# A change to a kernel

A Trainium2 kernel in Tile. Each change is traced through the code before it is run; then its result is given, and at the end why.

## The inputs

From the reference program:

~~~python
D_MODEL = 1024
BATCH = 1
SEQ = 512
DEPTH = 2
N_A = DEPTH // 2
N_B = DEPTH - N_A
HEAD_DIM = 64
MEM_LEN = 256
N_MEM_HEADS = 4
MEM_WIDTH = N_MEM_HEADS * HEAD_DIM
MIX_WIDTH = D_MODEL - MEM_WIDTH
CONV_CH = MIX_WIDTH
CONV_WIDTH = 31
N_FOX_HEADS = MIX_WIDTH // HEAD_DIM
D_FF = 2816
FFN_CONV_WIDTH = 3
BLOCK_Q = 128
RMS_EPS = 1e-6
LN_EPS = 1e-5
GRID_W = 64
CHUNK = 128
Q_BLOCK = 128
D_A = D_MODEL // 2
H_A = 8
HD_A = D_A // H_A
D_B = D_MODEL // 2
H_B = D_B // HEAD_DIM
KV_HEADS = 2
Q_PER_KV = H_B // KV_HEADS
D_KV = KV_HEADS * HEAD_DIM
ROPE_AXIS_DIM = HEAD_DIM // 2
ROPE_THETA = 10000.0
EPS = 1e-6
SPLITS = (D_A, D_A, D_A, D_B, D_KV, D_KV, D_B)
D_IN = sum(SPLITS)
D_MIX = D_A + D_B
_drawn_inputs = setup_inputs
def setup_inputs(seed=0):
    out = dict(first_inputs(seed))
    for name, value in second_inputs(seed + 1).items():
        if name != "x":
            out[name + "_2"] = value
    return out
def setup_inputs(seed=0):
    import zlib
    import numpy as np
    out = dict(_drawn_inputs(seed))
    spreads = {}
    factors = {'ln_b': 2.724, 'g_mem': 6.029, 'ln_a_b_2': 3.948, 'q_norm_g_2': 8.0, 'k_norm_g_2': 8.0}
    for name, (base, spread) in spreads.items():
        noise = np.random.default_rng([zlib.crc32(name.encode()), seed]).standard_normal(out[name].shape)
        drawn = base * np.exp(spread * noise) if base else spread * noise
        out[name] = __import__('jax').numpy.asarray(drawn.astype(out[name].dtype))
    for name, factor in factors.items():
        out[name] = (out[name] * factor).astype(out[name].dtype)
    return out
~~~

## The kernel

This version passes the check below. Parts that the changes do not touch are left out, as marked.

~~~python
from collections import deque
from contextlib import ExitStack
import concourse.bass as bass
import concourse.tile as tile
from concourse import mybir
from concourse._compat import with_exitstack
F32 = mybir.dt.float32
F32R = mybir.dt.float32r
I32 = mybir.dt.int32
AF = mybir.ActivationFunctionType
ALU = mybir.AluOpType
AX = mybir.AxisListType
ENG = mybir.EngineType
S = 512
D = 1024
KD = 8
MEM = 256
DFF = 2816
NP = DFF // 128
CH = 768
TAPS = 31
STEPS = 6
TAP0 = 4 * STEPS
NT = TAPS - TAP0
VW = S + 32
VAW = 256 + 12
RMS_EPS = 1e-6
LN_EPS = 1e-5
GROUPS = [list(range(0, 6)), list(range(6, 12)), list(range(12, 17)), list(range(17, 22))]
def ffn_steps():
    steps, todo = [], []
    for g, pairs in enumerate(GROUPS):
        for n, i in enumerate(pairs):
            steps.append(("pair", i))
            if n >= 1:
                steps += todo[:3]
                todo = todo[3:]
        steps += todo
        todo = [("down", g, m) for m in range(8)]
    return steps + todo
def weight_plan():
    plan = []
    def add(*names, cols=1024):
        plan.extend((n, cols) for n in names)
# ... lines 45 to 66 left out
    for l in range(2):
        add(f"bk{l}")
        add(*[f"bq{l}.{t}" for t in range(4)])
        add(*[f"bw{l}.{c}" for c in range(4)])
        add(f"bv{l}", f"bh{l}.0", f"bh{l}.1", f"bh{l}.2", f"ws{l}", f"bh{l}.3")
        add(*[f"bu{l}.{t}" for t in range(4)])
        add(*[f"bg{l}.{t}" for t in range(4)])
        add(*[f"bo{l}.{m}" for m in range(8)])
    offs, at = {}, 0
# ... lines 76 to 79 left out
PLAN, OFFS, WTOTAL = weight_plan()
ORDER = [n for n, _ in PLAN]
PCOLS = [
# ... lines 83 to 91 left out
PTOTAL = _at
OPB = 34
YB = 16
FOXS = (3,)
WRAW = 3
WLO = 3
WHI = 4
THB = 4
GF = 2
WARM = 16
VB = 3
SUBS = 4
@with_exitstack
def two_blocks_kernel(ctx: ExitStack, tc: tile.TileContext, xT, memT, wflat, params, ident_d, mask_d,
                      rope, sbrow, pgrow, out):
    nc = tc.nc
    V, A, G, T = nc.vector, nc.scalar, nc.gpsimd, nc.tensor
    gp = ctx.enter_context(tc.tile_pool(name="gp", bufs=1))
    pp = ctx.enter_context(tc.tile_pool(name="pp", bufs=1, space=bass.MemoryType.PSUM))
    def op(dt=F32R, n="op"):
        return gp.tile([128, 512], dt, tag="op", name=n, bufs=OPB)
    def ps(tag, bufs):
        return pp.tile([128, 512], F32, tag=tag, name=tag, bufs=bufs)
    def ps_mm():
        return ps("mm", 4)
    def ps_s():
        return ps("s", 2)
    def ps_t():
        return ps("t", 2)
    def small(shape, n, bufs=4):
        return gp.tile(shape, F32, tag=n, name=n, bufs=bufs)
    prm = gp.tile([128, PTOTAL], F32, name="prm")
    gmix = gp.tile([128, 16], F32, name="gmix")
    ident = gp.tile([128, 128], F32, name="ident")
    identr = gp.tile([128, 128], F32R, name="identr")
    maskr = gp.tile([128, 128], F32R, name="maskr")
    mraw = op(F32, "mraw")[:, :128]
    ones = gp.tile([128, 128], F32, name="ones")
    onesr = gp.tile([128, 128], F32R, name="onesr")
    gfp = gp.tile([128, 8], F32, name="gfp")
    qg8 = gp.tile([128, 2], F32, name="qg8")
    x = [gp.tile([128, S], F32, name=f"x{k}") for k in range(KD)]
    def P(name, i=0, w=1):
        if name == "g_mix":
            return gmix[:, i:i + w]
        o = POFF[name][0] + i
        return prm[:, o:o + w]
    def tt(o, a, b, f):
        V.tensor_tensor(out=o, in0=a, in1=b, op=f)
    def stt(o, a, s, b, f0, f1):
        V.scalar_tensor_tensor(out=o, in0=a, scalar=s, in1=b, op0=f0, op1=f1)
    def ts(o, a, s1, f0, s2=None, f1=None):
        if f1 is None:
            V.tensor_scalar(out=o, in0=a, scalar1=s1, scalar2=None, op0=f0)
        else:
            V.tensor_scalar(out=o, in0=a, scalar1=s1, scalar2=s2, op0=f0, op1=f1)
    def act(o, a, f, **k):
        A.activation(out=o, in_=a, func=f, **k)
    def f32(ap):
        return ap.bitcast(F32)
    def mm(o, l, r, start, stop):
        T.matmul(out=o, lhsT=l, rhs=r, start=start, stop=stop)
    def mm3(o, lh, ll, rh, rl, start, stop):
        mm(o, lh, rh, start, False)
        mm(o, lh, rl, False, False)
        mm(o, ll, rh, False, stop)
# ... lines 158 to 160 left out
    def later(n, fn):
        delayed.append((clock[0] + n, fn))
    def tick():
        clock[0] += 1
        while delayed and min(d[0] for d in delayed) <= clock[0]:
            i = min(range(len(delayed)), key=lambda j: delayed[j][0])
            delayed.pop(i)[1]()
        if back:
            back.popleft()()
    def flush():
        while delayed:
            i = min(range(len(delayed)), key=lambda j: delayed[j][0])
            delayed.pop(i)[1]()
    def drain():
        while back or delayed:
            tick()
    def run(gen, n=None):
        for _ in gen:
            tick()
            if n is not None:
                n -= 1
                if n == 0:
                    return False
        return True
    def chain(gens):
        for g in gens:
            yield from g
    def split(src, hi, lo, n=0):
        A.copy(hi, src)
        if n:
            later(n, lambda: tt(lo, src, f32(hi), ALU.subtract))
        else:
            tt(lo, src, f32(hi), ALU.subtract)
    def split_scaled(src, s, hi, lo, n=0):
        act(hi, src, AF.Copy, scale=s)
        if n:
            later(n, lambda: stt(lo, src, s, f32(hi), ALU.mult, ALU.subtract))
        else:
            stt(lo, src, s, f32(hi), ALU.mult, ALU.subtract)
    wat = {"dma": 0, "split": 0}
    raws, parts = {}, {}
    def wdma_to(i):
        while wat["dma"] <= min(i, len(ORDER) - 1):
            n = wat["dma"]
            off, c = OFFS[ORDER[n]]
            raws[n] = gp.tile([128, 1024], F32, tag="wraw", name="wraw", bufs=WRAW)
            nc.sync.dma_start(out=raws[n][:, :c], in_=wflat[off:off + 128 * c].rearrange("(p c) -> p c", p=128))
            wat["dma"] += 1
    def wsplit_to(i):
        while wat["split"] <= min(i, len(ORDER) - 1):
            n = wat["split"]
            wdma_to(n)
            if ORDER[n][:2] in ("cd", "ws"):
                return
            c = OFFS[ORDER[n]][1]
            raw = raws.pop(n)
            hi = gp.tile([128, 1024], F32R, tag="whi", name="whi", bufs=WHI)
            lo = gp.tile([128, 1024], F32R, tag="wlo", name="wlo", bufs=WLO)
# ... lines 219 to 222 left out
    def raw_weights(name):
        i = ORDER.index(name)
        assert wat["split"] == i
        wdma_to(i + 2)
        wat["split"] += 1
        return raws.pop(i)
    def weights(name):
        i = ORDER.index(name)
        wsplit_to(i)
        return i, parts.pop(i)
    def mt(name, ops, evac, ks=None, ahead=2):
        i, (hi, lo) = weights(name)
        o = ps_mm()
        n = len(ops)
        w = ops[0][0].shape[-1]
        for e, k in enumerate(ks or range(n)):
            c = slice(k * 128, (k + 1) * 128)
            mm3(o[:, :w], hi[:, c], lo[:, c], ops[k][0], ops[k][1], e == 0, e == n - 1)
            if e == 1:
                wsplit_to(i + ahead)
            yield
        evac(o)
    def mts(names, ops, evacs):
        ws = []
        for n in names:
            i, w = weights(n)
            ws.append(w)
        os = [ps_mm() for _ in names]
        for k in range(KD):
            c = slice(k * 128, (k + 1) * 128)
            for (hi, lo), o in zip(ws, os):
                mm3(o, hi[:, c], lo[:, c], ops[k][0], ops[k][1], k == 0, k == KD - 1)
            yield
        wsplit_to(i + 2)
        for e, o in zip(evacs, os):
            e(o)
    def token_major(names, ops, width, per, evac, ahead=2):
        nb = ops[0][0].shape[-1] // 128
        os = [ps_mm() for _ in range(nb)]
        for c, n in enumerate(names):
            i, (hi, lo) = weights(n)
            for kk in range(min(per, KD - c * per)):
                k = c * per + kk
                w = slice(kk * width, (kk + 1) * width)
                for t in range(nb):
                    b = slice(t * 128, (t + 1) * 128)
                    mm3(os[t][:, :width], ops[k][0][:, b], ops[k][1][:, b], hi[:, w], lo[:, w],
                        k == 0, k == KD - 1)
                    if kk == 0 and t == 1:
                        wsplit_to(i + ahead)
                    yield
        for t in range(nb):
            evac(t, os[t])
    def token_blocks(names, ops, width, per, evac):
        ws = []
        for n in names:
            i, w = weights(n)
            ws.append(w)
        for t in range(ops[0][0].shape[-1] // 128):
            o = ps_mm()
            b = slice(t * 128, (t + 1) * 128)
            for k in range(KD):
                hi, lo = ws[k // per]
                w = slice(k % per * width, (k % per + 1) * width)
                mm3(o[:, :width], ops[k][0][:, b], ops[k][1][:, b], hi[:, w], lo[:, w], k == 0, k == KD - 1)
                if k % 2:
                    yield
# ... lines 290 to 292 left out
    def colsum(srcs, rhs, w=1):
        nb = srcs[0].shape[-1] // 128
        o = ps_t()
        ov = o[:, :nb * len(srcs) * w].rearrange("p (b s w) -> p b s w", b=nb, w=w)
        for s, src in enumerate(srcs):
            for b in range(nb):
                mm(ov[:, b, s, :], src[:, b * 128:(b + 1) * 128], rhs, True, True)
        return ov
    def rsqrt(o, v):
        n = v.shape[-1]
        i = gp.tile([128, 40], I32, tag="rsi", name="rsi", bufs=1)[:, :n]
        t = gp.tile([128, 40], F32, tag="rst", name="rst", bufs=1)[:, :n]
        ts(i, v.bitcast(I32), 1, ALU.logical_shift_right)
        ts(o.bitcast(I32), i, -1.0, ALU.mult, float(0x5F3759DF), ALU.add)
        for _ in range(3):
            tt(t, o, o, ALU.mult)
            stt(t, t, -0.5, v, ALU.mult, ALU.mult)
            stt(o, t, 1.5, o, ALU.add, ALU.mult)
    def spread_a(r, w=128):
        nb = r.shape[1]
        R = gp.tile([128, 4, 128], F32, tag="spread", name="spread", bufs=1)
        V.tensor_copy(R[:, :nb, :].rearrange("p b (g w) -> p b g w", w=w),
                      r.unsqueeze(3).to_broadcast([128, nb, 128 // w, w]))
        return R, nb
    def spread_b(Rn, dst):
        R, nb = Rn
        o = ps_t()
        for b in range(nb):
            T.transpose(out=o[:, b * 128:(b + 1) * 128], in_=R[:, b, :], identity=ident)
        A.copy(dst, o[:, :nb * 128])
    def rb_tile():
        return gp.tile([128, S], F32, tag="rb", name="rb", bufs=1)
    class Sq:
        def __init__(self, n=S, tag="ss"):
            self.ss = gp.tile([128, n], F32, tag=tag, name=tag, bufs=1)
            self.n = n
            self.first = True
        def add(self, src, n=0, **k):
            if self.first:
                act(self.ss, src, AF.Square, **k)
                self.first = False
                return
            q = gp.tile([128, S], F32, tag="sq", name="sq", bufs=2)[:, :self.n]
            act(q, src, AF.Square, **k)
            if n:
                later(n, lambda: tt(self.ss, self.ss, q, ALU.add))
            else:
                tt(self.ss, self.ss, q, ALU.add)
    class Norm:
        def __init__(self, sq, d=D, eps=RMS_EPS):
            self.sq, self.d, self.eps = sq, d, eps
        def a(self):
            c = colsum([self.sq.ss], ones[:, 0:1])[:, :, 0, 0]
            n = c.shape[-1]
            v = small([128, 4], "var")
            self.r = small([128, 4], "rs4")
            ts(v[:, :n], c, 1.0 / self.d, ALU.mult, self.eps, ALU.add)
            rsqrt(self.r[:, :n], v[:, :n])
            self.R = spread_a(self.r[:, :n].unsqueeze(2))
        def b(self, dst=None):
            self.rb = rb_tile() if dst is None else dst
            spread_b(self.R, self.rb)
    def feed(k, gname, gi, sq=None, h=None, n=0):
        h = h or (op(), op())
        split_scaled(x[k], P(gname, gi + k), h[0], h[1], n)
        if sq is not None:
            sq.add(x[k], n)
        return h
    def residual(hs, sq, gname, gi):
        def done(m, o):
            tt(x[m], x[m], o, ALU.add)
            hs.append(feed(m, gname, gi, sq, None, 1))
        return done
    HALVES = ((slice(0, 64), slice(64, 128)), (slice(64, 128), slice(0, 64)))
    def stack_hi(src, tiles, dup):
        for hh, (r, o) in enumerate(HALVES):
            t = tiles[2 * hh] if dup else tiles[hh]
            A.copy(t[r], src[r])
            if dup:
                A.copy(t[o], src[r])
    def stack_lo(src, tiles, dup):
        for hh, (r, o) in enumerate(HALVES):
            if dup:
                h, l = tiles[2 * hh], tiles[2 * hh + 1]
                tt(l[r], src[r], f32(h[r]), ALU.subtract)
                A.copy(l[o], f32(l[r]))
            else:
                t = tiles[hh]
                tt(t[o], src[r], f32(t[r]), ALU.subtract)
    class Pair:
        def __init__(self, wp, nks, value, mask, sink):
            self.wp, self.nks, self.value, self.mask, self.sink = wp, nks, value, mask, sink
            self.nj = nks[-1] // 128
            self.scale = None
        def begin(self):
            self.sums = small([128, 8], "sums", 3)
            self.p = [[None] * 4 for _ in range(2)]
            self.t, self.turned = [None] * 2, [None] * 2
        def scores(self, hh, i):
            nk = self.nks[i]
            self.s = ps_s()
            q = slice(i * 128, (i + 1) * 128)
            terms = self.terms[hh]
            for a, (st, mv) in enumerate(terms):
                mm(self.s[:, :nk], st[:, q], mv[:, :nk], a == 0, a == len(terms) - 1 and not self.mask)
            if self.mask:
                mm(self.s[:, nk - 128:nk], identr, maskr, False, True)
        def maxima(self, hh, i):
            self.nm = small([128, 1], "nmx")
            V.reduce_max(out=self.nm, in_=self.s[:, :self.nks[i]], axis=AX.X, negate=True)
            if self.scale:
                tt(self.nm, self.nm, self.scale(hh, i), ALU.mult)
        def exps(self, hh, i):
            nk = self.nks[i]
            p = self.wp.tile([128, nk], F32, tag=f"p{i}", name=f"p{i}", bufs=3)
            self.p[hh][i] = p
            c = 4 * hh + i
            act(p, self.s[:, :nk], AF.Exp, bias=self.nm, scale=self.scale(hh, i) if self.scale else 1.0,
                accum_out=self.sums[:, c:c + 1])
        def first(self, j):
            return next(i for i, nk in enumerate(self.nks) if nk > j * 128)
        def turn(self, hh, j):
            i0 = self.first(j)
            self.t[hh] = ps_t()
            for i in range(i0, 4):
                T.transpose(out=self.t[hh][:, (i - i0) * 128:(i - i0 + 1) * 128],
                            in_=self.p[hh][i][:, j * 128:(j + 1) * 128], identity=ident)
        def turn_out(self, hh, j):
            w = (4 - self.first(j)) * 128
            th = self.wp.tile([128, S], F32, tag="th", name="th", bufs=THB)[:, :w]
            if hh == 0:
                A.copy(th, self.t[hh][:, :w])
            else:
                V.tensor_copy(th, self.t[hh][:, :w])
            self.turned[hh] = th
        def product(self, j):
            if j == 0:
                self.o = ps_mm()
            v = self.value(j)
            i0 = self.first(j) * 128
            for hh, (r, _) in enumerate(HALVES):
                mm(self.o[r, i0:], v[:, r], self.turned[hh], j == 0, j == self.nj - 1)
        def sums_a(self):
            ri = small([128, 8], "rinv", 2)
            V.reciprocal(out=ri, in_=self.sums)
            self.R = spread_a(ri.rearrange("p (h b) -> p b h", h=2), 64)
        def sums_b(self):
            self.rb = self.wp.tile([128, S], F32, tag="arb", name="arb", bufs=1)
            spread_b(self.R, self.rb)
        def finish(self):
            on = self.wp.tile([128, S], F32, tag="on", name="on", bufs=1)
            tt(on, self.o, self.rb, ALU.mult)
            self.sink(on)
    def attention(pairs, fill):
        for n in range(len(pairs) + 1):
            a = pairs[n] if n < len(pairs) else None
            b = pairs[n - 1] if n else None
            if a:
                a.begin()
# ... lines 452 to 477 left out
    def mem_attention(wp, qs, ks, vs, outs, qd_tile):
        pairs = []
        for t in range(2):
            def value(j, t=t):
                c = slice(j * 256 + t * 128, j * 256 + (t + 1) * 128)
                return vs[:, c]
            def sink(on, t=t):
                outs[t] = (op(), op())
                split(on, outs[t][0], outs[t][1], 1)
            p = Pair(wp, [256] * 4, value, False, sink)
            def prep(p=p, t=t):
                qd = [qd_tile() for _ in range(4)]
                stack_hi(qs[t], qd, True)
                stack_lo(qs[t], qd, True)
                p.terms = [[(qd[2 * hh + a], ks[t][:, hh * 256:(hh + 1) * 256]) for a in range(2)]
                           for hh in range(2)]
# ... lines 494 to 497 left out
    wp0 = ln0.enter_context(tc.tile_pool(name="l0", bufs=1, reuse_waits="tile"))
    dp = ln0.enter_context(tc.tile_pool(name="dram", bufs=1, space=bass.MemoryType.DRAM))
    part = ExitStack()
    wp = part.enter_context(tc.tile_pool(name="l0a", bufs=1, reuse_waits="tile"))
# ... lines 502 to 506 left out
    wdma_to(1)
    for k in range(3, KD):
        nc.sync.dma_start(out=x[k], in_=xT[k * 128:(k + 1) * 128, :])
    nc.sync.dma_start(out=prm, in_=params)
# ... lines 511 to 523 left out
    mrb = wp0.tile([128, MEM], F32, name="mrb")
    def mem_feed(c):
        hi, lo = op(), op()
        for a in range(2):
            cs = slice(a * MEM, (a + 1) * MEM)
            m_sq.add(mem_raw[c][:, cs])
            split_scaled(mem_raw[c][:, cs], P("g_mem", 2 * c + a), hi[:, cs], lo[:, cs])
            mem_ops.append((hi[:, cs], lo[:, cs]))
# ... lines 532 to 536 left out
    def load(i):
        raws4[i] = wp0.tile([128, 4, VW - 4], F32, tag="vr", name="vr", bufs=3)
        for r in range(4):
            nc.gpsimd.dma_start(out=raws4[i][32 * r:32 * r + 32, :, :],
                                in_=parked[i].rearrange("(g c) n -> c g n", g=4)[:, :, r:r + VW - 4])
    def conv(i):
        w = raw_weights(f"cd.{i}")
        o = ps_mm()
        for t in range(STEPS):
            for g in range(4):
# ... lines 547 to 556 left out
    def last_taps(i, v):
        def tap(n):
            if n == 0:
                vc.append(op(F32, "vc"))
            y = vc[i]
            src, w = v[:, TAP0 + n:TAP0 + n + S], P("w_dw_a", i * NT + n)
            if n == 0:
                act(y, src, AF.Identity, scale=w, bias=P("b_dw_a", i))
            else:
                stt(y, src, w, y, ALU.mult, ALU.add)
        taps.extend([lambda n=n: tap(n) for n in range(NT)])
    centre = {}
    vq = Sq()
    def centre_c():
        centre["c"] = colsum([vc[0]], ones[:, 0:1])[:, :, 0, 0]
    def centre_a():
        mu = small([128, 4], "mu")
        ts(mu, centre["c"], 1.0 / 128, ALU.mult)
        centre["R"] = spread_a(mu.unsqueeze(2))
    def centre_b():
        centre["b"] = op(F32, "mub")
        spread_b(centre["R"], centre["b"])
    def centred(i):
        tt(vc[i], vc[i], centre["b"], ALU.subtract)
        if i == 0:
            moments(0)
    def moments(i):
        vq.add(vc[i])
        if i:
            tt(vs, vs if i > 1 else vc[0], vc[i], ALU.add)
    def gated(i, oa, og):
        v = wp0.tile([128, VW], F32, tag="v", name="v", bufs=VB)
        V.memset(v[:, :30], 0.0)
        V.memset(v[:, S + 30:], 0.0)
        g = wp0.tile([128, S], F32, tag="gg", name="gg", bufs=1)
        tt(g, og, norm.rb, ALU.mult)
        act(g, g, AF.Sigmoid, bias=P("b_glu", 6 + i))
        tt(v[:, 30:S + 30], oa, norm.rb, ALU.mult)
        stt(v[:, 30:S + 30], v[:, 30:S + 30], P("b_glu", i), g, ALU.add, ALU.mult)
        d = dp.tile([128, VW], F32, tag="vd", name="vd", bufs=6)
# ... lines 597 to 599 left out
        if i < 3:
            load(i)
    h, hold = [], [ps_mm(), ps_mm()]
    with tc.manual_schedule():
        warm = op(F32, "warm").bitcast(mybir.dt.bfloat16)[:, :S]
        V.memset(warm, 0.0)
        A.copy(small([128, 1], "ov"), warm[:, :1])
        o = ps_t()
        for _ in range(WARM):
# ... lines 609 to 613 left out
        wsplit_to(1)
        ws = [weights(n)[1] for n in ("ga.0", "gg.0")]
        order = [(0, 0), (0, 1), (1, 0), (0, 2), (1, 1)]
        for k in range(3, KD):
            order += [(0, k), (1, k - 1)]
        done = 0
        for m, k in order + [(1, KD - 1)]:
            c = slice(k * 128, (k + 1) * 128)
            mm3(hold[m], ws[m][0][:, c], ws[m][1][:, c], h[k][0], h[k][1], k == 0, k == KD - 1)
            if (m, k) in ((0, 6), (0, 7)):
                wsplit_to(k - 4)
            if m == 0:
                if k + 3 < KD:
                    h.append(feed(k + 3, "g_mix", 0))
                if k > 2:
                    for _ in range(2):
                        if done < KD:
                            sq.add(x[done])
                            done += 1
# ... lines 633 to 636 left out
        tt(gfp, P("g_final", 0, 8), P("pre_g", 0, 8), ALU.mult)
        ts(qg8, P("qn", 0, 2), 0.125, ALU.mult)
        wsplit_to(3)
    pause = [lambda: None] * 5
# ... lines 641 to 650 left out
    def gate(i):
        pair = []
        yield from mt(f"ga.{i}", h, pair.append)
        yield from mt(f"gg.{i}", h, pair.append)
        gated(i, *pair)
    with tc.manual_schedule():
        run(gate(1))
        run(gate(2))
    memk = [[], []]
    memv = [op(F32, "memv") for _ in range(2)]
    def mem_key(l):
        def evac(o):
            kf = wp0.tile([128, MEM], F32, tag="mkf", name="mkf", bufs=2)
            tt(kf, o[:, :MEM], mrb, ALU.mult)
            kt = op()
            memk[l].append(kt)
            t = [kt[:, :MEM], kt[:, MEM:]]
            later(28 * l, lambda: stack_hi(kf, t, False))
            later(28 * l + 1, lambda: stack_lo(kf, t, False))
        return evac
    def mem_value(l, ahead=2):
        def evac(t, o):
            cs = slice(t * 256, (t + 1) * 256)
            act(memv[l][:, cs], o[:, :256], AF.Copy, scale=m_norm.r[:, t:t + 1])
        return token_major([f"mv{l}.{c}" for c in range(2)], mem_ops, 256, 4, evac, ahead)
    def queries(to, alloc, nm):
        def evac(o):
            q = alloc()
            stt(q, o, 0.125, nm.rb, ALU.mult, ALU.mult)
            to.append(q)
        return evac
    qs = []
    to_q = queries(qs, lambda: wp0.tile([128, S], F32, tag="qm", name="qm", bufs=2), norm)
# ... lines 684 to 692 left out
    def fill(n, s):
        if n == 0 and s == 4:
            pairs[1].prep()
        if taps:
            taps.popleft()()
        run(gates, GF)
    attention(pairs, fill)
    for _ in gates:
# ... lines 701 to 704 left out
    with tc.manual_schedule():
        for i in range(6):
            if 1 <= i < 4:
                load(i + 2)
            if i == 5:
                drain()
                first = ORDER.index("mk1.0")
                back.extend([lambda: wsplit_to(first), lambda: wsplit_to(first + 1)])
                act(small([128, 1], "ov"), ones[:, :1], AF.Silu)
            run(conv(i))
        moments(5)
        keys = chain([mt(f"mk1.{t}", mem_ops, mem_key(1), None, 0) for t in range(2)])
        run(keys, 8)
        c = colsum([vs, vq.ss], ones[:, 0:1])[:, :, :, 0]
        dm, var, r = (small([128, 4], n) for n in ("mu", "var", "rs4"))
        ts(dm, c[:, :, 0], 1.0 / CH, ALU.mult)
        R = spread_a(dm.unsqueeze(2))
        ts(var, c[:, :, 1], 1.0 / CH, ALU.mult)
        m2 = small([128, 4], "m2", 1)
        tt(m2, dm, dm, ALU.mult)
        tt(var, var, m2, ALU.subtract)
        ts(var, var, 0.0, ALU.max, LN_EPS, ALU.add)
        rsqrt(r, var)
        dmb = op(F32, "dmb")
        spread_b(R, dmb)
        R = spread_a(r.unsqueeze(2))
        for i in range(SUBS):
            G.tensor_tensor(out=vc[i], in0=vc[i], in1=dmb, op=ALU.subtract)
        wsplit_to(first + 3)
        run(keys, 8)
# ... lines 735 to 740 left out
        def normed(i):
            if i >= SUBS:
                tt(vc[i], vc[i], dmb, ALU.subtract)
            stt(vc[i], vc[i], P("ln_g", i), lnb, ALU.mult, ALU.mult)
            act(vc[i], vc[i], AF.Silu, bias=P("ln_b", i))
            hl = op(), op()
            A.copy(hl[0], vc[i])
            mixed.append(hl)
        def normed_lo(i):
            hl = mixed[2 + i]
            tt(hl[1], vc[i], f32(hl[0]), ALU.subtract)
        wsplit_to(first + 4)
        normed(0)
# ... lines 754 to 768 left out
    def ffn(l, h, sq, done):
        with tc.tile_pool(name=f"ffn{l}", bufs=1, reuse_waits="tile") as wp:
            norm = Norm(sq)
            ops = {}
            ys = {}
            def half(i, hf, o):
                wn = ("ug", "uv")[hf]
                w = POFF["w_dw_f"][0] + (l * 44 + hf * NP + i) * 3
                u = wp.tile([128, S], F32, tag=wn, name=wn, bufs=2)
                y = wp.tile([128, S], F32, tag="y" + wn, name="y" + wn, bufs=2)
                tt(u, o, norm.rb, ALU.mult)
                act(y, u, AF.Copy, scale=prm[:, w + 2:w + 3])
                ys[i, hf] = y
                def taps():
                    stt(y[:, 1:], u[:, :S - 1], prm[:, w + 1:w + 2], y[:, 1:], ALU.mult, ALU.add)
                    stt(y[:, 2:], u[:, :S - 2], prm[:, w:w + 1], y[:, 2:], ALU.mult, ALU.add)
                    if hf == 0:
                        act(y, y, AF.Silu, bias=P("b_dw_f", l * 44 + i))
                        return
                    stt(y, y, P("b_dw_f", l * 44 + NP + i), ys[i, 0], ALU.add, ALU.mult)
                    ops[i] = [wp.tile([128, S], F32R, tag="yop", name="yop", bufs=YB) for _ in range(2)]
                    split(y, ops[i][0], ops[i][1], 1)
                later(2, taps)
            for step in ffn_steps():
                if step[0] == "down":
                    g, m = step[1:]
                    last = g == len(GROUPS) - 1
                    if last and m == 0:
                        flush()
                    run(mt(f"dn{l}.{g}.{m}", [ops[i] for i in GROUPS[g]],
                           lambda o: done(m, o) if last else tt(x[m], x[m], o, ALU.add)))
                    continue
                i = step[1]
                gate = mt(f"ug{l}.{i}", h, lambda o: half(i, 0, o))
                val = mt(f"uv{l}.{i}", h, lambda o: half(i, 1, o))
                if i == 0:
# ... lines 805 to 810 left out
                    half(i, 0, hold[0])
                else:
                    run(gate)
                run(val)
# ... lines 815 to 818 left out
    with tc.tile_pool(name="l1", bufs=1, reuse_waits="tile") as wp:
        norm = Norm(sq1)
        qs, hold = [], []
        to_q = queries(qs, lambda: wp.tile([128, S], F32, tag="qm", name="qm", bufs=2), norm)
# ... lines 823 to 830 left out
        Q = []
        to_Q = queries(Q, lambda: op(F32, "qf"), norm)
        def last_query():
            for k, _ in enumerate(mt("q.5", h, to_Q)):
                feed(k, "g_kv", 0, None, h[k], 1)
                yield
        qgen = chain([mt(f"q.{t}", h, to_Q) for t in range(5)] + [last_query()])
        def qd_tile():
            return wp.tile([128, S], F32R, tag="qd", name="qd", bufs=6)
# ... lines 840 to 842 left out
        def fill(n, s):
            if n == 0 and s == 4:
                pairs[1].prep()
            run(qgen, 2)
# ... lines 847 to 849 left out
        y = wp.tile([128, S], F32, tag="th", name="fy", bufs=THB)
        e = wp.tile([128, S], F32, tag="th", name="fe", bufs=THB)
        u = wp.tile([128, S], F32, tag="th", name="fu", bufs=THB)
        cum = wp.tile([128, S], F32, tag="th", name="fc", bufs=THB)
        ch = wp.tile([128, S], F32R, tag="p3", name="ch", bufs=3)
        st = wp.tile([128, S], F32, name="st")
        kx = [wp.tile([128, S], F32R, name=f"kx{i}") for i in range(4)]
        fr = gp.tile([128, 4, 128], F32, tag="spread", name="spread", bufs=1)
        V.memset(fr, 0.0)
        def gates():
            o = ps_t()
            for b in range(4):
                T.transpose(out=o[:, b * 128:(b + 1) * 128], in_=fr[:, b, :], identity=ident)
            ts(y, o, P("b_f"), ALU.add)
            stt(e, y, -1.0, y, ALU.mult, ALU.min)
            act(e, e, AF.Exp)
        def logs():
            ts(u, e, 1.0, ALU.add)
            stt(e, u, -1.0, e, ALU.add, ALU.subtract)
            act(u, u, AF.Ln)
        def sums():
            tt(u, u, e, ALU.subtract)
            stt(y, y, 0.0, u, ALU.min, ALU.subtract)
            V.memset(e, 1.0)
            V.tensor_tensor_scan(out=cum, data0=e, data1=y, initial=0.0, op0=ALU.mult, op1=ALU.add)
            A.copy(ch, cum)
            tt(cum, cum, f32(ch), ALU.subtract)
        def rows():
            for n, o in (("fq", st), ("fk", y)):
                ts(o, f32(ch), P(n, 1), ALU.mult, P(n, 0), ALU.add)
                stt(o, cum, P(n, 2), o, ALU.mult, ALU.add)
            for i, t in enumerate(kx):
                r = HALVES[i % 2][1]
                A.copy(t[r], y[r])
        val = [[None] * 2 for _ in range(3)]
        def value(c):
            def evac(t, o):
                if t % 2 == 0:
                    val[c][t // 2] = op(F32, "val")
                cs = slice((t % 2) * 256, (t % 2) * 256 + 256)
                act(val[c][t // 2][:, cs], o[:, :256], AF.Copy, scale=norm.r[:, t:t + 1])
                if c == 0:
                    ts(fr[:, t, :].rearrange("p (g w) -> p g w", w=16)[:, :, :12],
                       o[:, 256:VAW].unsqueeze(1).to_broadcast([128, 8, 12]), norm.r[:, t:t + 1], ALU.mult)
            return evac
# ... lines 895 to 900 left out
        K = []
        def key(o):
            kf = wp.tile([128, S], F32, tag="qm", name="kf", bufs=2)
            tt(kf, o, norm.rb, ALU.mult)
            K.append(kf)
# ... lines 906 to 910 left out
        def fox(p):
            def value(j):
                c = (j % 2) * 256 + (p % 2) * 128
                return val[p // 2][j // 2][:, c:c + 128]
            def sink(on):
                mixed.append((op(), op()))
                split(on, *mixed[-1], 1)
            pair = Pair(wp, [128, 256, 384, 512], value, True, sink)
            def prep():
                ks = [wp.tile([128, S], F32R, tag="ks", name="ks", bufs=4) for _ in range(2)]
# ... lines 921 to 932 left out
                for hh, (r, o) in enumerate(HALVES):
                    l = qd[2 * hh + 1]
                    tt(l[r], Q[p][r], f32(qd[2 * hh][r]), ALU.subtract)
                    G.tensor_scalar(out=l[o], in0=st[o], scalar1=P("onehot", 2 * p + hh)[o], scalar2=1.0,
                                    op0=ALU.mult, op1=ALU.mult)
# ... lines 938 to 942 left out
        for _ in pairs[0].prep():
# ... lines 944 to 949 left out
        def fill(n, s):
            p = n + 1
            if s == 0 and p < 6:
                nexts[p] = pairs[p].prep()
            if run(kgen, 2 if s in FOXS and n < 5 else 1):
                if n >= 5 and len(outk) < 6:
                    outk.append(next(ogen))
                tick()
            if p in nexts:
                next(nexts[p], None)
# ... lines 960 to 965 left out
    def final(m, o):
        tt(x[m], x[m], o, ALU.add)
        hl = (op(), op())
        split_scaled(x[m], gfp[:, m:m + 1], hl[0], hl[1], 1)
        sq1.add(x[m], 1)
        sq2.add(x[m], 2, scale=P("g_final", m))
        h.append(hl)
    ffn(1, hs, sq, final)
    class NormTwo:
        def a(self):
            c = colsum([sq1.ss, sq2.ss], ones[:, 0:1])[:, :, :, 0]
            v = small([128, 4], "var")
            rf = small([128, 4], "rs4")
            ts(v, c[:, :, 0], 1.0 / D, ALU.mult, RMS_EPS, ALU.add)
            rsqrt(rf, v)
            v = small([128, 4], "var")
            r = small([128, 4], "rs4")
            ts(v, c[:, :, 1], 1.0 / D, ALU.mult)
            tt(v, v, rf, ALU.mult)
            tt(v, v, rf, ALU.mult)
            ts(v, v, RMS_EPS, ALU.add)
            rsqrt(r, v)
            tt(r, r, rf, ALU.mult)
            self.r, self.rf = r, rf
            self.R = spread_a(r.unsqueeze(2))
        def b(self):
            self.rb = rb_tile()
            spread_b(self.R, self.rb)
            self.R = spread_a(self.rf.unsqueeze(2))
        def c(self):
            self.rbf = wp.tile([128, S], F32, name="rbf")
            spread_b(self.R, self.rbf)
    for l in range(2):
        with tc.tile_pool(name=f"b{l}", bufs=1, reuse_waits="tile") as wp:
            def work(tag, bufs=1, dt=F32):
                return wp.tile([128, S], dt, tag=tag, name=tag, bufs=bufs)
            cos, sin = work("cos"), work("sin")
            sbt = wp.tile([128, 4, 128], F32, name="sbt")
            nc.sync.dma_start(out=cos, in_=rope[:, :S])
            nc.sync.dma_start(out=sin, in_=rope[:, S:])
            nc.sync.dma_start(out=sbt, in_=sbrow[l].rearrange("p (t i) -> p t i", t=4))
            norm = NormTwo() if l == 0 else Norm(sq1)
            sqs, Qs, kd = [], [], []
            kraw = []
            def turned(qg, dst, dup):
                d = {}
                def s0():
                    d["sw"] = work("sw", 2)
                    V.stream_shuffle(out=d["sw"], in_=qg, mask=[(j + 16) % 32 for j in range(32)])
                def s1():
                    tt(qg, qg, cos, ALU.mult)
                    tt(d["sw"], d["sw"], sin, ALU.mult)
                def s2():
                    tt(qg, qg, d["sw"], ALU.add)
                    d["t"] = [op() for _ in range(4 if dup else 2)]
                    dst.append(d["t"])
                    stack_hi(qg, d["t"], dup)
                def s3():
                    stack_lo(qg, d["t"], dup)
                return [s0, s1, s2, s3]
            def squares(o):
                q = op(F32, "rsq")
                act(q, o, AF.Square)
                sqs.append(q)
            def key(o):
                raw = op(F32, "raw")
                act(raw, o, AF.Copy, scale=P("kn", l))
                squares(o)
                kraw.append(raw)
            def query(o):
                raw = op(F32, "raw")
                act(raw, o, AF.Copy, scale=qg8[:, l:l + 1])
                squares(o)
                back.extend(turned(raw, Qs, False))
            if l == 0:
# ... lines 1041 to 1043 left out
                for t in range(4):
# ... lines 1045 to 1047 left out
                    if t == 1:
                        norm.c()
            else:
                gen = mts([f"bk{l}", f"bq{l}.0", f"bq{l}.1"], h, [key, query, query])
                for k in range(KD + 1):
                    if k < KD:
                        update(k)
                    if k:
# ... lines 1056 to 1061 left out
                run(mt(f"bq{l}.3", h, query))
            fac = small([128, 4, 10], "fac", 1)
            fr = small([128, 4, 10], "fr", 1)
            def head_norms():
                c = colsum(sqs, P("sel", 0, 2), 2)
                r2 = small([128, 4], "r2", 1)
                tt(r2, norm.r, norm.r, ALU.mult)
                ts(fac, c.rearrange("p b s w -> p b (s w)"), 1.0 / 64, ALU.mult)
                tt(fac, fac, r2.unsqueeze(2).to_broadcast([128, 4, 10]), ALU.mult)
                ts(fac, fac, RMS_EPS, ALU.add)
                rsqrt(fr.rearrange("p b s -> p (b s)"), fac.rearrange("p b s -> p (b s)"))
                tt(fac, fr, norm.r.unsqueeze(2).to_broadcast([128, 4, 10]), ALU.mult)
            def key_scale():
                R = spread_a(fac[:, :, 0:2], 64)
                f = work("sw", 2)
                def s1():
                    spread_b(R, f)
                def s2():
                    tt(kraw[0], kraw[0], f, ALU.mult)
                return [s1, s2] + turned(kraw[0], kd, True)
            va = []
            mv4 = small([128, 4, 2], "mv4", 1)
            rv4 = small([128, 4], "rv4", 1)
            rs4 = small([128, 4], "rn4", 1)
            def gate_value(t, o):
                v = wp.tile([128, S], F32, tag=f"p{t}", name="va", bufs=3)
                va.append(v)
                act(v, o, AF.Copy, scale=norm.r[:, t:t + 1])
                def stats():
                    bs = small([128, 6], "bs")
                    V.bn_stats(out=bs, in_=v)
                    V.bn_aggr(out=mv4[:, t, :], in_=bs)
                back.append(stats)
            def gate_scale():
                ts(rv4, mv4[:, :, 1], RMS_EPS, ALU.add)
                rsqrt(rs4, rv4)
            def gate_norm(t):
                ts(va[t], va[t], mv4[:, t, 0:1], ALU.subtract, rs4[:, t:t + 1], ALU.mult)
            gen = token_major([f"bw{l}.{c}" for c in range(4)], h, 512, 2, gate_value)
            run(gen, 3)
# ... lines 1102 to 1107 left out
            def attn_value(o):
                vt = work("vt")
                tt(vt, o, norm.rb, ALU.mult)
                def turn():
                    o = ps_t()
                    for b in range(4):
                        T.transpose(out=o[:, b * 128:(b + 1) * 128], in_=vt[:, b * 128:(b + 1) * 128], identity=ident)
                    vv.append(op(F32, "vv"))
                    A.copy(vv[0], o)
                later(2, turn)
            run(mt(f"bv{l}", h, attn_value))
            gb = []
            def gate_b(o):
                g = op(F32, "gate")
                tt(g, o, norm.rb, ALU.mult)
                act(g, g, AF.Silu)
                gb.append(g)
            z = []
            def spatial():
                w = raw_weights(f"ws{l}")
                o = ps_mm()
                ov = o.rearrange("p (t i) -> p t i", t=4)
                for t in range(4):
                    for e, r in enumerate(HALVES[0]):
                        c = (2 * t + e) * 128
                        mm(ov[r, t, :], ones[:, :64], w[:, c:c + 128], True, True)
                for t in range(4):
                    stt(sbt[:, t, :], ov[:, t, :], P("lnb2", 4 * l + t), sbt[:, t, :], ALU.mult, ALU.add)
                yield
                for t in range(4):
                    z.append(op(F32, "z"))
                    o = ps_mm()
                    for cc in range(4):
                        for e, r in enumerate(HALVES[0]):
# ... lines 1142 to 1157 left out
            def gate_u(t):
                def evac(o):
                    u = work("u")
                    tt(u, o, norm.rb, ALU.mult)
                    tt(z[t], z[t], u, ALU.mult)
                return evac
            def gate_a(t):
                def evac(o):
                    g = work(f"g{t}") if t > 1 else work(("cos", "sin")[t])
                    tt(g, o, norm.rb, ALU.mult)
                    ga.append(g)
                return evac
            def finish_a(t):
                act(ga[t], ga[t], AF.Silu)
                tt(z[t], z[t], ga[t], ALU.mult)
                ya[t] = (op(), op())
                split(z[t], ya[t][0], ya[t][1], 1)
            pairs = []
            for t in range(4):
                def value(j):
                    cs = slice(j * 128, (j + 1) * 128)
                    return vv[0][:, cs]
                def sink(on, t=t):
                    tt(on, on, gb[t], ALU.mult)
                    yb[t] = (op(), op())
                    split(on, yb[t][0], yb[t][1], 1)
# ... lines 1184 to 1186 left out
                pairs.append(p)
            jobs = chain([mt(f"bu{l}.{t}", h, gate_u(t)) for t in range(4)]
                         + [mt(f"bg{l}.{t}", h, gate_a(t)) for t in range(4)])
            if l == 0:
                for k in range(KD):
                    back.append(lambda k=k: stt(x[k], x[k], P("g_final", k), norm.rbf, ALU.mult, ALU.mult))
            def fill(n, s):
                if run(jobs, 2):
                    tick()
                if n == 4 and s < 4:
                    if s == 0:
                        run(jobs)
                    finish_a(s)
            attention(pairs, fill)
            drain()
            kin = [4, 5, 6, 0, 1, 2, 3, 7]
            ops = ya + yb
            if l == 0:
                sq, sq1 = Sq(), Sq()
                og, h = [], []
                def out_tile(m):
                    def evac(o):
                        g = op(F32, "og")
                        sq.add(o, 1)
                        act(g, o, AF.Copy, scale=P("post_g", m))
                        og.append(g)
                    return evac
                for m in range(8):
                    run(mt(f"bo0.{m}", ops, out_tile(m), kin))
                flush()
                post = Norm(sq)
                post.a()
                post.b()
                def update(k):
                    tt(og[k], og[k], post.rb, ALU.mult)
                    tt(x[k], x[k], og[k], ALU.add)
                    h.append((op(), op()))
                    act(h[k][0], x[k], AF.Copy, scale=P("pre_g", 8 + k))
                def update_lo(k):
                    stt(h[k][1], x[k], P("pre_g", 8 + k), f32(h[k][0]), ALU.mult, ALU.subtract)
                    sq1.add(x[k])
                continue
            pg = [op(F32, "pg") for _ in range(2)]
            for hf in range(2):
                nc.sync.dma_start(out=pg[hf], in_=pgrow[:, hf * 512:(hf + 1) * 512])
            xt = [op(F32, "xt") for _ in range(8)]
            for t in range(4):
                for hf in range(2):
                    o = ps_t()
                    for k in range(4):
                        T.transpose(out=o[:, k * 128:(k + 1) * 128], in_=x[4 * hf + k][:, t * 128:(t + 1) * 128],
                                    identity=ident)
                    A.copy(xt[2 * t + hf], o)
            og = [[None] * 2 for _ in range(4)]
            osq = small([128, 8], "osq", 1)
            def out_half(hf, t, o):
                c = 2 * t + hf
                j = gp.tile([128, S], F32, tag="sq", name="sq", bufs=2)
                act(j, o, AF.Square, accum_out=osq[:, c:c + 1])
                og[t][hf] = op(F32, "og")
                tt(og[t][hf], o, pg[hf], ALU.mult)
            def out_rows(t):
                v, r = small([128, 1], "ov"), small([128, 1], "or")
                tt(v, osq[:, 2 * t:2 * t + 1], osq[:, 2 * t + 1:2 * t + 2], ALU.add)
                ts(v, v, 1.0 / D, ALU.mult, RMS_EPS, ALU.add)
                rsqrt(r, v)
                for hf in range(2):
                    g = og[t][hf]
                    stt(g, g, r, xt[2 * t + hf], ALU.mult, ALU.add)
                    nc.sync.dma_start(out=out[t * 128:(t + 1) * 128, hf * 512:(hf + 1) * 512], in_=g)
            ops = [ops[k] for k in kin]
            run(token_major([f"bo1.{c}" for c in range(4)], ops, 512, 2, lambda t, o: out_half(0, t, o)))
            ws = []
            for c in range(4):
                i = ORDER.index(f"bo1.{4 + c}")
                if i in parts:
                    hi, lo = parts.pop(i)
                    ws += [(hi[:, k * 512:(k + 1) * 512], lo[:, k * 512:(k + 1) * 512]) for k in range(2)]
                    continue
                wdma_to(i)
                raw = raws.pop(i)
                wdma_to(i + 2)
                for kk in range(2):
                    hl = op(), op()
                    split(raw[:, kk * 512:(kk + 1) * 512], hl[0], hl[1])
                    ws.append(hl)
            for t in range(4):
                b = slice(t * 128, (t + 1) * 128)
                o = ps_mm()
                for k in range(KD):
                    mm3(o, ops[k][0][:, b], ops[k][1][:, b], ws[k][0], ws[k][1], k == 0, k == KD - 1)
                out_half(1, t, o)
                out_rows(t)
def _layout(inputs):
    import numpy as np
    a = {k: np.asarray(v) for k, v in inputs.items()}
    def ktile(w):
        k, m = w.shape
        return w.reshape(k // 128, 128, m).transpose(1, 0, 2).reshape(128, -1)
    c = {}
    wm = a["w_mem_kv"]
    for l in range(2):
        for t in range(2):
            c[f"mk{l}.{t}"] = ktile(wm[l][:, t * 128:(t + 1) * 128])
            c[f"mv{l}.{t}"] = ktile(wm[l][t * 512:(t + 1) * 512, 256:])
    wa = a["w_in_a"][0]
    for i in range(6):
        c[f"ga.{i}"] = ktile(wa[:, i * 128:(i + 1) * 128])
        c[f"gg.{i}"] = ktile(wa[:, CH + i * 128:CH + (i + 1) * 128])
    wd = a["w_dw_a"][0, :TAP0].reshape(STEPS, 4, 6, 4, 32)
    diag = np.arange(32)
    for i in range(6):
        t = np.zeros((4, 32, STEPS, 4, 32), wa.dtype)
        t[:, diag, :, :, diag] = wd[:, :, i].transpose(3, 1, 0, 2)
        c[f"cd.{i}"] = t.reshape(128, 128 * STEPS)
    wb = a["w_in_b"][0]
    for t in range(2):
        c[f"qm0.{t}"] = ktile(wa[:, 2 * CH + t * 128:2 * CH + (t + 1) * 128])
        c[f"qm1.{t}"] = ktile(wb[:, CH + t * 128:CH + (t + 1) * 128])
    wk = a["w_kvf"]
    for t in range(6):
        c[f"q.{t}"] = ktile(wb[:, t * 128:(t + 1) * 128])
        c[f"k.{t}"] = ktile(wk[:, t * 128:(t + 1) * 128])
    wv = wk[:, CH:2 * CH]
    va = np.concatenate([wv[:, :256], wk[:, 2 * CH:]], axis=1)
    for i in range(3):
        c[f"va.{i}"] = ktile(va[i * 384:(i + 1) * 384])
    for i in range(2):
        c[f"vb.{i}"] = ktile(wv[i * 512:(i + 1) * 512, 256:512])
        c[f"vc.{i}"] = ktile(wv[i * 512:(i + 1) * 512, 512:])
    for l in range(2):
        wo = a["w_out"][l]
        wo = np.concatenate([wo[CH:], wo[:CH]], axis=0)
        for m in range(8):
            c[f"o{l}.{m}"] = ktile(wo[:, m * 128:(m + 1) * 128])
        wu, wd = a["w_up"][l], a["w_down"][l]
        for i in range(NP):
            c[f"ug{l}.{i}"] = ktile(wu[:, i * 128:(i + 1) * 128])
# ... lines 1325 to 1330 left out
    for l in range(2):
# ... lines 1332 to 1336 left out
        for t in range(4):
            s = slice(t * 128, (t + 1) * 128)
            c[f"bq{l}.{t}"], c[f"bg{l}.{t}"] = ktile(q[:, s]), ktile(ga[:, s])
            c[f"bh{l}.{t}"], c[f"bu{l}.{t}"] = ktile(gb[:, s]), ktile(u[:, s])
            c[f"bw{l}.{t}"] = ktile(va[t * 256:(t + 1) * 256])
        c[f"ws{l}"] = a["spatial_w_2"][l].transpose(2, 0, 1).reshape(128, 1024)
        wo = a["w_out_2"][l]
        wo = np.concatenate([wo[:512], wo[512:][perm]], axis=0)
        if l == 0:
            for m in range(8):
                c[f"bo0.{m}"] = ktile(wo[:, m * 128:(m + 1) * 128])
        else:
            wo = wo.reshape(8, 128, D)[[4, 5, 6, 0, 1, 2, 3, 7]].reshape(D, D)
            for m in range(8):
                q, hf = m % 4, m // 4
                c[f"bo1.{m}"] = ktile(wo[q * 256:(q + 1) * 256, hf * 512:(hf + 1) * 512])
    wflat = np.concatenate([c[n].reshape(-1) for n, _ in PLAN])
    def cols(v):
        return v.reshape(-1, 128).T
# ... lines 1356 to 1362 left out
    p["b_f"] = np.tile(np.concatenate([a["b_f"], np.zeros(4, f)]), 8)[:, None]
    p["fq"] = np.tile(np.repeat(np.array([[1, 0, 0], [1, 0, 0], [0, 1, 0], [0, 0, 1]], f), 16, axis=0), (2, 1))
    p["fk"] = np.tile(np.repeat(np.array([[0, -1, 0], [0, 0, -1], [1, 0, 0], [1, 0, 0]], f), 16, axis=0), (2, 1))
# ... lines 1366 to 1388 left out
def kernel(**inputs):
# ... lines 1390 to 1396 left out
    for name, v in _layout(inputs).items():
        v = _np.ascontiguousarray(v)
        arrays[f"in_{name}_dram"] = v
        args.append(nc.dram_tensor(f"in_{name}_dram", v.shape, _mybir.dt.from_np(v.dtype), kind="ExternalInput").ap())
    args.append(nc.dram_tensor("out_0_dram", (S, D), _mybir.dt.float32, kind="ExternalOutput").ap())
    with _tile.TileContext(nc) as tc:
        two_blocks_kernel(tc, *args)
    r = _run(nc, [arrays], core_ids=[0])
    return _np.ascontiguousarray(r.results[0]["out_0_dram"])[None]
~~~

## The check

Each version is built for the chip and then run in the instruction-level simulator with its race detector on. The run must end, and the outputs must be finite and agree with the reference within bounds. A version can fail by a data race, a semaphore race, a deadlock, NaN or inf, wrong values, a read of memory that it has not written, or a refusal by the build. The simulator fills memory that was never written with NaN and refuses most reads of bytes that still belong to an earlier tile. Tile gives a tile its slot at its first write; tiles of one tag take their slots in the order in which the code first writes them, while other ready work may be reordered; a deadlock over slots is found when the kernel is built. The race detector takes semaphore waits and drains, with what follows from them, as order. Queue order serves between TensorE's matmuls and transposes, except in the row-tile case below; on another engine it does not order a compute instruction's write after an earlier compute instruction's read, whatever the distance. It also counts as data races, when nothing orders them, two engines on one PSUM bank and 32-partition quadrant, reads included; two matmuls from different row tiles of one tiling mode into one bank and quadrant; and two Pool instructions in which different Q7 cores both read or both write the same 16 partitions, the cores being counted from each operand's start partition. A wait on an engine's compute instruction covers its earlier compute instructions. Most reads of SBUF or PSUM bytes last written under another tensor's name are refused, padding included.

## Change 1, to the kernel above

~~~diff
--- before.py
+++ after.py
@@ -1229,7 +1229,8 @@
             pg = [op(F32, "pg") for _ in range(2)]
             for hf in range(2):
                 nc.sync.dma_start(out=pg[hf], in_=pgrow[:, hf * 512:(hf + 1) * 512])
-            xt = [op(F32, "xt") for _ in range(8)]
+                ts(pg[hf], pg[hf], -1.0 / 8192, ALU.mult)
+            xt = [work(f"p{i % 4}", 3) for i in range(8)]
             for t in range(4):
                 for hf in range(2):
                     o = ps_t()
@@ -1243,13 +1244,18 @@
                 c = 2 * t + hf
                 j = gp.tile([128, S], F32, tag="sq", name="sq", bufs=2)
                 act(j, o, AF.Square, accum_out=osq[:, c:c + 1])
-                og[t][hf] = op(F32, "og")
+                og[t][hf] = work("sw", 2) if hf else op(F32, "og")
                 tt(og[t][hf], o, pg[hf], ALU.mult)
             def out_rows(t):
-                v, r = small([128, 1], "ov"), small([128, 1], "or")
-                tt(v, osq[:, 2 * t:2 * t + 1], osq[:, 2 * t + 1:2 * t + 2], ALU.add)
-                ts(v, v, 1.0 / D, ALU.mult, RMS_EPS, ALU.add)
-                rsqrt(r, v)
+                r, q = small([128, 1], "or"), small([128, 1], "oq")
+                v = osq[:, 2 * t + 1:2 * t + 2]
+                ts(v, v, 1.0 / D, ALU.mult, osq[:, 2 * t:2 * t + 1], ALU.add)
+                i = small([128, 1], "ov").bitcast(I32)
+                ts(i, v.bitcast(I32), 1, ALU.logical_shift_right)
+                ts(r.bitcast(I32), i, -1.0, ALU.mult, float(0x5F3759DF), ALU.add)
+                for c in (3.0, 12.0, 768.0):
+                    ts(q, r, r, ALU.mult, v, ALU.mult)
+                    ts(r, q, c, ALU.subtract, r, ALU.mult)
                 for hf in range(2):
                     g = og[t][hf]
                     stt(g, g, r, xt[2 * t + hf], ALU.mult, ALU.add)
@@ -1271,12 +1277,15 @@
                     split(raw[:, kk * 512:(kk + 1) * 512], hl[0], hl[1])
                     ws.append(hl)
             for t in range(4):
-                b = slice(t * 128, (t + 1) * 128)
-                o = ps_mm()
-                for k in range(KD):
-                    mm3(o, ops[k][0][:, b], ops[k][1][:, b], ws[k][0], ws[k][1], k == 0, k == KD - 1)
-                out_half(1, t, o)
-                out_rows(t)
+                ts(osq[:, 2 * t:2 * t + 1], osq[:, 2 * t:2 * t + 1], 1.0 / D, ALU.mult, RMS_EPS, ALU.add)
+            with tc.manual_schedule():
+                for t in range(4):
+                    b = slice(t * 128, (t + 1) * 128)
+                    o = ps_mm()
+                    for k in range(KD):
+                        mm3(o, ops[k][0][:, b], ops[k][1][:, b], ws[k][0], ws[k][1], k == 0, k == KD - 1)
+                    out_half(1, t, o)
+                    out_rows(t)
 def _layout(inputs):
     import numpy as np
     a = {k: np.asarray(v) for k, v in inputs.items()}
~~~

### Trace

1. The hunks, in order.
- Hunk 1a: a VectorE `ts` scales each `pg[hf]` in place by -1/8192 after its DMA.
- Hunk 1b: `xt` leaves tag `op` for pool `wp`, tags `p0` to `p3`, `bufs=3`, two tiles of [128, 512] fp32 per tag.
- Hunk 2a: `og[t][1]` takes tag `sw` (2 slots); `og[t][0]` stays in `op`.
- Hunk 2b: `out_rows` builds `v` in place in `osq[:, 2t+1]` and runs its own inverse square root on `small` tiles `or`, `oq`, `ov`.
- Hunk 3: the even columns of `osq` are scaled first; the last matmul loop goes under `tc.manual_schedule()`.

2. The variance. Before: `(osq[2t] + osq[2t+1]) / D + RMS_EPS`. After: column 2t becomes `osq[2t]/D + RMS_EPS`, then `ts(v, v, 1.0 / D, ALU.mult, osq[:, 2 * t:2 * t + 1], ALU.add)` gives `osq[2t+1]/D + osq[2t]/D + RMS_EPS`. The two are equal. Are the even columns written before they are scaled? `run(token_major(..., lambda t, o: out_half(0, t, o)))` ends with `evac(t, os[t])` for t = 0..3, which writes columns 0, 2, 4, 6 by `accum_out=osq[:, c:c + 1]`, and stands above the new loop. Columns 1, 3, 5, 7 are written by `out_half(1, t, o)` on the line before `out_rows(t)`. Each column is scaled once.

3. The iteration. Let y0 be the seed and y1, y2, y3 the old Newton values, y' = y(3 - v y²)/2. The new lines give `q = r·r·v`, `r = (q - c)·r`.
- c = 3: r1 = (v y0² - 3) y0 = -2 y1.
- c = 12: q = 4 v y1², r2 = (4 v y1² - 12)(-2 y1) = 8 y1 (3 - v y1²) = 16 y2.
- c = 768: q = 256 v y2², r3 = 256 (v y2² - 3) · 16 y2 = -4096 y2 (3 - v y2²) = -8192 y3.

`og = o · pg`, with `pg` carrying -1/8192, so `stt(g, g, r, xt, mult, add)` yields `o · pg_old · y3 + xt`. Sign and factor cancel, and every factor is a power of two. The magnitudes stay small: q is near 1, 4 and 256. The `c` of this loop is local to `out_rows`, apart from the `c` of `out_half`.

4. The scaling of `pg`. The `ts` is indented inside `for hf in range(2)`, so each half is scaled once, after the `dma_start` that fills all 512 columns. Its only reader is `tt(og[t][hf], o, pg[hf], ALU.mult)`, written later in the code. Tile draws the DMA-to-VectorE and VectorE-to-VectorE waits from these accesses.

5. Operand legality. `ts(q, r, r, ALU.mult, v, ALU.mult)` has two pointer scalars, both fp32, both [128, 1] in SBUF from partition 0. The Trainium skill, "DVE: scalar operands, raw-bit mode, write accounting and state across instructions", requires two pointer scalars to share a dtype; they do. `ts(r, q, c, ALU.subtract, r, ALU.mult)` mixes an fp32 immediate with an fp32 pointer, and its output is also its pointer scalar. One value per partition is read and one written, so the old value feeds the product. `i` is an fp32 tile viewed as int32, 4 bytes each way, written by the shift before the seed line reads it, under the one name `ov`. The seed line repeats the one in `rsqrt`. `v` starts at byte 4(2t+1), a multiple of 4.

6. Same-engine hazards. The chain `v`, `i`, `r`, `q`, `r` uses fresh [128, 1] values as pointer scalars on consecutive VectorE instructions. The Trainium skill, "VectorE: DVE Perf Modes", warns that such a read is stale without a semaphore. The chain also has writes after reads: `q` is rewritten in trip 2 after trip 1 read it, and `r` after `q`'s line read it. Each rewrite of `q` reads the `r` that the previous reader of `q` wrote, and each rewrite of `r` reads the new `q`, so the read-after-write wait covers them. `manual_schedule` is not `tile_critical`, the block for custom synchronisation. The trace takes `manual_schedule` to fix order while Tile still assigns semaphores, and this stays a residual doubt.

7. Slots of `p0` to `p3`. `xt[i]` has tag `p{i % 4}`: xt0, xt4 on `p0`; xt1, xt5 on `p1`; xt2, xt6 on `p2`; xt3, xt7 on `p3`. Each tag has 3 slots, matching `bufs=3` in `exps` and `gate_value`, and two `xt` are live per tag. The earlier holders are `va` and the probability tiles, whose printed readers (`bn_stats`, `gate_norm`, `turn`) precede `drain()`; the lines of `spatial` and `attention` that use them are partly left out, and both stand before `xt` in the code. Size: `va` is already [128, S] fp32 on these tags, 2 KiB per partition, so no slot grows. `A.copy(xt[2 * t + hf], o)` fills each whole tile before `out_rows` reads it.

8. Slots of `sw`. Earlier holders are `d["sw"]` and `f`, read by `s1`, `s2` from `back`, which `drain()` empties. Trip t = 0: `og[0][1]` takes slot 0, `tt` writes it whole, `stt` updates it, the DMA stores it. Trip 1 takes slot 1. Trip 2 needs the slot of `og[0][1]`, released after the trip-0 store; trip 3 waits on the trip-1 store. Can those stores depend on later work? The trip-0 store needs only trip-0 instructions, all earlier in code order, and sits on the sync queue behind the `wdma_to` loads. The last of those loads waits for a `wraw` slot freed by a split into `whi` and `wlo`; the `split(raw...)` lines into `hl`, which also precede the block, need `op` slots. No cycle forms.

9. Pressure on `op`. Eight `xt` and four `og` leave the tag, so 12 of the 34 slots are relieved. The new tag `oq` costs four slots of a few bytes. `or`, `oq` and `ov` have 4 slots for 4 trips, and the shared `rsi`, `rst` waits drop out for these calls with the tiles themselves.

10. PSUM under the fixed order. Tag `mm` has 4 banks. The four `os` of `token_major` are released by `out_half(0, ...)`, which needs `sq` slots (no readers of `j`), `op` slots and `pg[0]`, none from inside the block. Each trip takes one bank with `start` at k = 0. ScalarE's Square and VectorE's `tt` both read `o` in one bank, an unchanged pair that Tile serialises by bank. Pending `later(1, ...)` low halves of `yb` and `ya` are traced by `drain()` before any of this.

11. Weighing. The arithmetic reproduces the old result, all new reads have a writer under the same name, and the slot counts close. The riskiest new access is the rewrite of an `sw` slot by `og[2][1]` while the trip-0 store may be in flight; `work("sw", 2)` makes it a new tile that waits for the release after `nc.sync.dma_start(out=out[...], in_=g)`. Next come the aliased scalar in `ts(r, q, c, ALU.subtract, r, ALU.mult)` and the pointer reads under `manual_schedule`. No fault follows from the printed lines, so the version is expected to pass.

Verdict before the run: it passes the check (chance of passing: 82 in 100).

### Result

The version passed the check.

## Why change 1 passed

A near version deadlocked:

~~~text
DeadlockException: Deadlock detected!
Tile op_13578 (needed by I-13580, InstTensorTensor from kernel.py::140) is waiting for a slot of tag 'op' (without tag= or offset=, a tile's tag is its name) of pool 'gp' (bufs=34); all of that tag's slots are held by og_13555, og_13559, og_13563, og_13567, op_12782, op_12783, op_12997, op_12998, op_13211, op_13212, op_13279, op_13280, op_13309, op_13310, op_13331, op_13332, op_13353, op_13354, op_13362, op_13363, op_13569, op_13570, op_13573, op_13574, op_13577, pg_13367, xt_13372, xt_13373, xt_13374, xt_13375, xt_13376, xt_13377, xt_13378, xt_13379.
[cut]
~~~

From that version to this one:

~~~diff
--- before.py
+++ after.py
@@ -1231,5 +1231,5 @@
                 nc.sync.dma_start(out=pg[hf], in_=pgrow[:, hf * 512:(hf + 1) * 512])
                 ts(pg[hf], pg[hf], -1.0 / 8192, ALU.mult)
-            xt = [op(F32, "xt") for _ in range(8)]
+            xt = [work(f"p{i % 4}", 3) for i in range(8)]
             for t in range(4):
                 for hf in range(2):
@@ -1245,5 +1245,5 @@
                 j = gp.tile([128, S], F32, tag="sq", name="sq", bufs=2)
                 act(j, o, AF.Square, accum_out=osq[:, c:c + 1])
-                og[t][hf] = op(F32, "og")
+                og[t][hf] = work("sw", 2) if hf else op(F32, "og")
                 tt(og[t][hf], o, pg[hf], ALU.mult)
             def out_rows(t):
~~~

The deciding rule comes from the message: a tile of tag `op` waits until one of the `bufs=34` slots is released, and a cycle over slots is a deadlock.

The near version kept `xt` in `op`. Its message lists 34 holders: four `og`, 21 tiles named `op`, one `pg`, eight `xt`. Of the 21, sixteen are likely the `ya`/`yb` operands and five likely the first `ws` halves. The waiting `op_13578`, needed by an `InstTensorTensor`, is likely the low half of a `split(raw[...], hl[0], hl[1])`. The holders are read by the last matmul loop, `out_half(1, ...)` or `out_rows`, and each trip runs all eight `ws` before those two.

The line that closes this is `xt = [work(f"p{i % 4}", 3) for i in range(8)]`: eight holders leave `op`, 26 remain. If all four `bo1` chunks took the raw path, the peak would be 16 + 4 + 1 + 16 = 37, over 34; with the likely two raw chunks it is 16 + 4 + 1 + 8 = 29. `work("sw", 2) if hf` keeps the later `og` out of `op`; its separate necessity is not run.

The original kernel also has `xt` in `op`. The `xt` copies cannot be delayed past the `ws` halves, since tiles of one tag are first written in code order. Likely Tile, without the `manual_schedule` block, ran matmuls of later trips on the `ws` already split, which frees `ya`/`yb` slots; isolating that is not run.

On a chip. No chip run of this version is shown, and a pass in the simulator leaves that open.

The trace in hindsight. Step 9 decided it, but only by noting relief: 8 + 4 = 12 tiles leave `op`. It never counted the remaining holders against 34, so step 8's "No cycle forms", which rests on `split(raw...)` getting `op` slots, was untested. How many `bo1` chunks take the raw path depends on `wsplit_to`, partly left out. Step 11 ranked the `sw` rewrite as riskiest; the near run shows the `op` count was the tight place.

Step 7 rested on left-out lines of `spatial` and `attention`; step 6 guessed at `manual_schedule`. The pass settles, for the simulator only, that the race detector found the pointer-scalar chain ordered and the aliased `r` gave values within bounds.

To carry over. When a change fixes the order of a final block or moves tiles between pool tags, list every tile of the shared tag that stays live until that block, add the tiles still to be allocated before it can start, and compare the sum with `bufs`.
